# A change to a kernel

A Trainium2 kernel in Tile. Each change is traced through the code before it is run; then its result is given, and at the end why.

## The inputs

From the reference program:

~~~python
D_MODEL = 1024
BATCH = 1
SEQ = 512
DEPTH = 2
HEAD_DIM = 64
N_HEADS = D_MODEL // HEAD_DIM
BRANCH_WIDTH = N_HEADS * HEAD_DIM
N_MIXERS = 2
DILATED_PAIRS = ((128, 1), (512, 4), (2048, 16))
N_DIL_GROUPS = len(DILATED_PAIRS)
T5_BUCKETS = 32
T5_MAX_DISTANCE = 1024
GRID_W = 64
NA_ROWS = 8
NA_COLS = 16
NA_COL_BLOCK = 16
NA_SLAB = NA_COL_BLOCK + NA_COLS
RMS_EPS = 1e-6
NEG_INF = -1e30
N_A_LAYERS = (DEPTH + N_MIXERS - 1) // N_MIXERS
N_B_LAYERS = DEPTH // N_MIXERS
A_IN_COLS = N_DIL_GROUPS * 3 * BRANCH_WIDTH + BRANCH_WIDTH
B_IN_COLS = 4 * BRANCH_WIDTH
kernel_name = "hybrid_dilated_neighbourhood_encoder"
_drawn_inputs = setup_inputs
def setup_inputs(seed: int = 0) -> dict:
    key = jax.random.key(seed)
    ks = jax.random.split(key, 13)
    f32 = jnp.float32
    x = jax.random.normal(ks[0], (BATCH, SEQ, D_MODEL), f32)
    norm_gain = 1.0 + 0.02 * jax.random.normal(ks[1], (DEPTH, D_MODEL), f32)
    a_w_in = jax.random.normal(ks[2], (N_A_LAYERS, D_MODEL, A_IN_COLS), f32) * D_MODEL ** -0.5
    a_w_out = jax.random.normal(ks[3], (N_A_LAYERS, BRANCH_WIDTH, D_MODEL), f32) * BRANCH_WIDTH ** -0.5
    a_q_gain = 1.0 + 0.02 * jax.random.normal(ks[4], (N_A_LAYERS, N_DIL_GROUPS, HEAD_DIM), f32)
    a_k_gain = 1.0 + 0.02 * jax.random.normal(ks[5], (N_A_LAYERS, N_DIL_GROUPS, HEAD_DIM), f32)
    t5_bias = 0.1 * jax.random.normal(ks[6], (N_DIL_GROUPS * N_HEADS, T5_BUCKETS), f32)
    b_w_in = jax.random.normal(ks[7], (N_B_LAYERS, D_MODEL, B_IN_COLS), f32) * D_MODEL ** -0.5
    b_w_out = jax.random.normal(ks[8], (N_B_LAYERS, BRANCH_WIDTH, D_MODEL), f32) * BRANCH_WIDTH ** -0.5
    b_q_gain = 1.0 + 0.02 * jax.random.normal(ks[9], (N_B_LAYERS, HEAD_DIM), f32)
    b_k_gain = 1.0 + 0.02 * jax.random.normal(ks[10], (N_B_LAYERS, HEAD_DIM), f32)
    b_rpb = 0.1 * jax.random.normal(ks[11], (N_B_LAYERS, N_HEADS, 2 * NA_ROWS - 1, 2 * NA_COLS - 1), f32)
    return {"x": x, "norm_gain": norm_gain, "a_w_in": a_w_in, "a_w_out": a_w_out,
            "a_q_gain": a_q_gain, "a_k_gain": a_k_gain, "t5_bias": t5_bias,
            "b_w_in": b_w_in, "b_w_out": b_w_out, "b_q_gain": b_q_gain,
            "b_k_gain": b_k_gain, "b_rpb": b_rpb}
def setup_inputs(seed=0):
    import zlib
    import numpy as np
    out = dict(_drawn_inputs(seed))
    spreads = {}
    factors = {'norm_gain': 8.0,
     'a_q_gain': 8.0,
     'a_k_gain': 8.0,
     't5_bias': 8.0,
     'b_q_gain': 8.0,
     'b_k_gain': 8.0,
     'b_rpb': 7.248}
    for name, (base, spread) in spreads.items():
        noise = np.random.default_rng([zlib.crc32(name.encode()), seed]).standard_normal(out[name].shape)
        drawn = base * np.exp(spread * noise) if base else spread * noise
        out[name] = __import__('jax').numpy.asarray(drawn.astype(out[name].dtype))
    for name, factor in factors.items():
        out[name] = (out[name] * factor).astype(out[name].dtype)
    return out
~~~

## The kernel

This version passes the check below. Parts that the changes do not touch are left out, as marked.

~~~python
import math
from contextlib import ExitStack, contextmanager, nullcontext
from functools import partial
from itertools import chain, cycle, islice
import numpy as np
import concourse.bass as bass
import concourse.tile as tile
from concourse import mybir
from concourse.masks import make_identity
from concourse._compat import with_exitstack
F32 = mybir.dt.float32
F32R = mybir.dt.float32r
I32 = mybir.dt.int32
AF = mybir.ActivationFunctionType
ALU = mybir.AluOpType
AX = mybir.AxisListType
PSUM = bass.MemoryType.PSUM
DRAM = bass.MemoryType.DRAM
P = 128
S = 512
D = 1024
DH = 64
NHC = 8
KT = 8
EPS = 1e-6
SCALE = DH ** -0.5
BIG = 1e30
EXT = S + 64
H = S // 2
KH = KT // 2
SLOTS = 8
PB = 4
G = 24
UNIT = 0.375
A_HC = 1280 * KT
A_OUT = A_HC * NHC
B_IN = A_OUT + KT * D
B_MAIN = [("qk", 0), ("v", 0), ("g", 0), ("qk", 1), ("g", 1), ("g", 2), ("qk", 2),
          ("g", 3), ("qk", 3), ("v", 1), ("g", 4), ("g", 5), ("g", 6), ("g", 7)]
B_COLS = {"qk": 512, "v": 512, "g": P}
B_OUT = B_IN + 4 * D * KT
W_COLS = B_OUT + KT * D
# ... lines 43 to 54 left out
):
    nc = tc.nc
    ctx.enter_context(tc.manual_schedule(engines={mybir.EngineType.PE}))
    cp = ctx.enter_context(tc.tile_pool(name="cp", bufs=1))
    big = ctx.enter_context(tc.tile_pool(name="big", bufs=1))
    wp = ctx.enter_context(tc.tile_pool(name="wp", bufs=3))
    wk = ctx.enter_context(tc.tile_pool(name="wk", bufs=2))
    ps_acc = ctx.enter_context(tc.tile_pool(name="ps_acc", bufs=4, space=PSUM))
    ps_side = ctx.enter_context(tc.tile_pool(name="ps_side", bufs=4, space=PSUM))
    dr = ctx.enter_context(tc.tile_pool(name="dr", bufs=1, space=DRAM))
    held = [False]
    class Ordered:
        def __init__(self, engine):
            self.engine = engine
        def __getattr__(self, name):
            f = getattr(self.engine, name)
            def call(*args, **kw):
                m = f(*args, **kw)
                return tc.keep_in_program_order(m) if held[0] else m
            return call
    @contextmanager
    def in_order():
        was, held[0] = held[0], True
        yield
        held[0] = was
    vec, act, pol, syn = (Ordered(e) for e in (nc.vector, nc.scalar, nc.gpsimd, nc.sync))
    def sb(t, off, dims):
        return bass.AP(t.tensor, t.offset + off, [t.ap[0]] + dims)
# ... lines 83 to 92 left out
    def bank(name):
        return ps_side.tile([P, 512], F32, tag="side", name=name)
    ident = cp.tile([P, P], F32, name="ident")
    make_identity(nc, ident)
    ones = wp.tile([P, S], F32R, tag="wh", name="ones", bufs=6)
    vec.memset(ones.bitcast(F32), 1.0)
    one = cp.tile([P, 1], F32, name="one")
    vec.memset(one, 1.0)
    xm_d = dr.tile([P, KT, S], F32, name="xm_d")
    l0_d = dr.tile([16, 4, 400], F32, name="l0_d")
    l12_d = dr.tile([16, 512], F32, name="l12_d")
    lb_d = dr.tile([P, 376], F32, name="lb_d")
    gb_d = dr.tile([P, 248], F32, name="gb_d")
    y_d = dr.tile([P, NHC, S], F32, name="y_d")
    hn_h = big.tile([P, KT, S], F32R, name="hn_h")
    hn_l = big.tile([P, KT, S], F32R, name="hn_l")
    mix_h = big.tile([P, 4, 4, H], F32R, tag="yh", name="mix_h")
    mix_l = big.tile([P, 4, 4, H], F32R, tag="yl", name="mix_l")
    def unit(r, ss, n):
        v = wk.tile([P, 32], F32, tag="nv", name="nv", bufs=1)[:, :n]
        a = wk.tile([P, 32], F32, tag="na", name="na")[:, :n]
        vec.tensor_scalar(v, ss, 1.0 / DH, EPS, op0=ALU.mult, op1=ALU.add)
        vec.tensor_scalar(r.bitcast(I32), v.bitcast(I32), -0.5, float(0x5F3759DF), op0=ALU.mult, op1=ALU.add)
        vec.tensor_mul(a, r, r)
        vec.tensor_mul(a, a, v)
        vec.scalar_tensor_tensor(a, a, -10.0 / 3.0, a, op0=ALU.add, op1=ALU.mult)
        vec.scalar_tensor_tensor(r, a, 5.0, r, op0=ALU.add, op1=ALU.mult)
        vec.tensor_mul(a, r, r)
        vec.scalar_tensor_tensor(a, a, -0.5 * UNIT ** 2, v, op0=ALU.mult, op1=ALU.mult)
        vec.scalar_tensor_tensor(r, a, 1.5, r, op0=ALU.add, op1=ALU.mult)
    def rsqrt(eng, r, ss, n, scale):
        v = wk.tile([P, 32], F32, tag="nv", name="nv", bufs=1)
        a = wk.tile([P, 32], F32, tag="na", name="na")
# ... lines 126 to 139 left out
    def cast(raw, n):
        h = wp.tile([P, 512], F32R, tag="wh", name="wh", bufs=6)[:, :n]
        m = act.copy(h, raw)
        if len(rounded) <= KT:
            rounded.append(m.ins)
        return h, raw, n
    def rest(h, raw, n, eng):
        l = wp.tile([P, 512], F32R, tag="wl", name="wl", bufs=5)[:, :n]
        eng.tensor_sub(l, raw, h.bitcast(F32))
        return h, l
    class Raw:
        def __init__(self, off, cols):
            self.off, self.cols, self.first, self.last, self.tile = off, cols, None, None, None
        def used(self, at):
            self.first = at if self.first is None else min(self.first, at)
            self.last = at if self.last is None else max(self.last, at)
    class Plan:
        def __init__(self):
            self.jobs, self.raws, self.sums = [], [], {}
        def raw(self, off, cols=1024):
            self.raws.append(Raw(off, cols))
            return self.raws[-1]
        def use(self, raw, n):
            step = 384 if n == 384 else 512
            for c in range(0, raw.cols, step):
                raw.used(len(self.jobs))
                self.jobs.append((raw, c, step, min(n, step)))
        def plain(self, off, n, ks):
            per = 1024 // n
            for k in range(0, ks, per):
                m = min(per, ks - k)
                self.use(self.raw(off + k * n, m * n), n)
        def sum(self, at, dst, a, b, eng):
            for raw in (dst, a, b):
                raw.used(at)
            self.sums.setdefault(at, []).append(lambda: eng.tensor_add(home(dst), a.tile, b.tile))
        def add(self, at, dst, off):
            dst.used(at)
            src = lambda: w[:, off : off + dst.cols]
            self.sums.setdefault(at, []).append(
                lambda: pol.dma_start(dst.tile, src(), accum_op=ALU.add)
            )
# ... lines 182 to 197 left out
        def loads(self, ahead):
            at, free = {}, []
            for raw in sorted(self.raws, key=lambda r: r.first):
                due = max(0, raw.first - (0 if raw.off is None else ahead(raw)))
                if len(free) == SLOTS:
                    due = max(due, free.pop(0) + 1)
                assert due <= raw.first, (due, raw.first)
                free.append(raw.last + 1)
                free.sort()
                at.setdefault(due, []).append(raw)
            return at
    plan = Plan()
    for i in (1, 0):
        plan.plain(512 * KT * i, 512, KT)
    start_jobs = len(plan.jobs)
    for hc in range(1, NHC):
        plan.mixed(hc)
    plan.plain((NHC - 1) * A_HC + 1024 * KT, 128, KT)
    plan.plain((NHC - 1) * A_HC + 1152 * KT, 128, KT)
    mixed_jobs = len(plan.jobs)
    def outs(b):
        for n, ks in ((512, KT - 1), (384, KT - 1), (512, 1), (384, 1), (128, KT)):
            plan.plain(b, n, ks)
            b += n * ks
    outs(A_OUT)
    at_b = B_IN
    for kind, _ in B_MAIN:
        plan.plain(at_b, B_COLS[kind], KT)
        at_b += B_COLS[kind] * KT
    outs(B_OUT)
    def lead(raw):
        return 4 if raw.first < start_jobs else 12 if raw.first < mixed_jobs else 6
    behind, begun = [], []
    def home(raw):
        if raw.tile is None:
            raw.tile = wp.tile([P, 1024], F32, tag="wraw", name="wraw", bufs=SLOTS)
        return raw.tile
    def load(raw):
        home(raw)
        if raw.off is None:
            return
        dst, src = raw.tile[:, : raw.cols], w[:, raw.off : raw.off + raw.cols]
        if not begun:
            syn.dma_start(dst[:, :512], src[:, :512])
            begun.append(load_x(1, 2))
            dst, src = dst[:, 512:], src[:, 512:]
        syn.dma_start(dst, src)
        if behind:
            behind.pop()()
    def splitter(at):
        if at < start_jobs:
            return vec
        if at < mixed_jobs:
            pair, n = divmod(at - start_jobs, 32)
            return pol if (12 if pair else 16) <= n < (32 if pair else 28) and n % 3 else vec
        return pol if at * 2 % 5 < 2 else vec
    def splits():
        casts, queue, due = [], [], plan.loads(lead)
        for at, (raw, c, step, n) in enumerate(plan.jobs):
            for r in due.get(at, ()):
                load(r)
            for add in plan.sums.get(at, ()):
                add()
            casts.append(((*cast(raw.tile[:, c : c + step], step), splitter(at)), n))
            if len(casts) > 1:
                done, m = casts.pop(0)
                queue.append((*rest(*done), m))
            if len(queue) > 4:
                yield queue.pop(0)
        done, m = casts.pop(0)
        queue.append((*rest(*done), m))
        yield from queue
    def steps():
        for h, l, n in splits():
            for c in range(0, h.shape[1], n):
                yield h[:, c : c + n], l[:, c : c + n]
    clock = [0.0]
    stamp = {("qk", -1): 0, ("w", -1): 0}
    stamp |= {("yb", -i, "y"): 0 for i in (1, 2, 3)}
    def matmul(o, l, r, share=1, **kw):
        cols = max(r.free_size() / 2.4, l.free_size() / 1.2)
        clock[0] += (cols if r.dtype == F32R else r.free_size() * 4 / 2.4 * l.free_size() / P) / share
        nc.tensor.matmul(o, l, r, **kw)
    def transpose(o, i):
        clock[0] += 109
        nc.tensor.transpose(o, i, ident)
    def mm3(o, lh, ll, rh, rl, first, last, **kw):
        matmul(o, lh, rh, start=first, stop=False, **kw)
        matmul(o, lh, rl, start=False, stop=False, **kw)
        matmul(o, ll, rh, start=False, stop=last, **kw)
    def mm3_heads(os, lh, ll, rh, rl, last):
        for n, (l, r) in enumerate(((lh, rh), (lh, rl), (ll, rh))):
            for hd in range(2):
                hs = slice(64 * hd, 64 * hd + 64)
                matmul(os[hd], l(hs), r(hs), share=2, start=(n == 0), stop=(last and n == 2))
    timers = []
    def later_on(delay, job):
        timers.append((clock[0] + delay, job))
        timers.sort(key=lambda t: t[0])
    def tick(all_of=False):
        while timers and (all_of or timers[0][0] <= clock[0]):
            timers.pop(0)[1]()
    chores = []
    def chore(now):
        if now and chores and next(chores[0], "end") == "end":
            chores.pop(0)
    def product(acc, stat, open_, evac, guard=None):
        if open_:
            acc += [ps_acc.tile([P, 512], F32, tag="acc", name="acc") for _ in range(2)]
        for k in range(KH):
            chore(1 <= k < KH - 1)
# ... lines 309 to 311 left out
            for i in range(2):
                sh, sl = (t[:, P * i : P * i + P] for t in stat(k))
                mm3(acc[i], sh, sl, h, l, open_ and k == 0, k == KH - 1, skip_group_check=True)
                if k == KH - 1:
                    evac(i, acc[i])
                yield
    def project(stat_h, stat_l, n, evac, guard, need=None, after=None):
        acc = {i: ps_acc.tile([P, 512], F32, tag="acc", name="acc") for i in range(4)}
        both = 1 if need or after else 2
        for k0 in range(0, KT, both):
# ... lines 322 to 327 left out
            ws = [next(wsteps) for _ in ks]
            if need and not k0:
                h, l = ws[0]
                for n_, (s, m) in enumerate(((stat_h, h), (stat_h, l), (stat_l, h))):
# ... lines 332 to 335 left out
            for i in range(4):
                for k, (h, l) in zip(ks, ws):
# ... lines 338 to 340 left out
                    yield
                if i == 1 and both == 2:
                    chore(1 <= k0 < KT - 2)
            if after:
                yield "xn", k0
                after(k0)
    def project_t(acc):
        acc.append(ps_acc.tile([P, 512], F32, tag="acc", name="acc"))
        for k in range(KT):
            h, l = next(wsteps)
            mm3(acc[0], h, l, hn_h[:, k, :], hn_l[:, k, :], k == 0, k == KT - 1)
            yield
    def squares(v, ss, i, ns, on_act=True):
        sq = wk.tile([P, 512], F32, tag="sq", name="sq")[:, : ns * 64]
        if on_act:
            act.activation(sq, v, AF.Square)
        else:
            pol.tensor_mul(sq, v, v)
        def add():
            vec.tensor_reduce(
                ss[:, i * ns : (i + 1) * ns], sq.rearrange("p (a b) -> p a b", b=64), axis=AX.X, op=ALU.add
            )
        later_on(800, add) if held[0] else add()
    def squares_soon(*args):
        later_on(800, partial(squares, *args)) if held[0] else squares(*args)
    def head_norm(raw, ss, ns, first):
        rs = wk.tile([P, 32], F32, tag="rs", name="rs")
        unit(rs[:, : 4 * ns], ss[:, : 4 * ns], 4 * ns)
        def scale(i):
            if ns == 4 and first:
                for n in range(ns):
                    v = raw[:, i, 64 * n : 64 * n + 64]
                    act.activation(v, v, AF.Copy, scale=rs[:, i * ns + n : i * ns + n + 1])
                return
            by = rs[:, i * ns : (i + 1) * ns].unsqueeze(2).to_broadcast([P, ns, 64])
            v = raw[:, i, : ns * 64].rearrange("p (a b) -> p a b", b=64)
            return vec.tensor_mul(v, v, by)
        for i in range(4):
            later_on(600 + 1000 * i, partial(scale, i)) if held[0] else scale(i)
    def transpose4(raw, c):
        tp = bank("tp")
        for i in range(4):
            transpose(tp[:, i * P : (i + 1) * P], raw[:, i, c : c + P])
        return tp
    def by_class(t):
        return t.rearrange("p (t j r) -> p t j r", t=4, j=4)
    def by_place(t):
        return t.rearrange("p (t r j) -> p t j r", t=4, j=4)
    rs_n = cp.tile([P, 4], F32, name="rs_n")
    def spread():
        pa = bank("pa")
        for t in range(4):
            transpose(pa[:, P * t : P * t + P], rs_n[:, t : t + 1].to_broadcast([P, P]))
        return pa
    def row_scale(ssq):
        rsqrt(vec, rs_n, ssq, 4, 1.0 / D)
    xn = wk.tile([P, 4096 + G], F32, tag="pt", name="pt", bufs=1)
# ... lines 398 to 400 left out
    def load_x(k0, k1):
        a, b = (G + S * k0 if k0 else 0), G + S * k1
        syn.dma_start(xn[:, a:b], xt[:, a:b])
    warm = cp.tile([P, 1], F32, name="warm")
# ... lines 405 to 418 left out
    gk = cp.tile([P, 4], F32, name="gk")
# ... lines 420 to 423 left out
    def norm(layer, k, xk):
        g = ng[:, layer, k : k + 1]
        h, l = hn_h[:, k, :], hn_l[:, k, :]
        act.activation(h, xk, AF.Copy, scale=g)
        return vec.scalar_tensor_tensor(l, xk, g, h.bitcast(F32), op0=ALU.mult, op1=ALU.subtract)
    def square_a(k):
        if k == 0:
            st["ssq"] = wk.tile([P, S], F32, tag="eg", name="ssq", bufs=1)
        sq = wk.tile([P, 512], F32, tag="p", name="sqx", bufs=PB) if k else st["ssq"]
        with tc.issue_after(rounded[k + 1]):
            act.activation(sq, x_all[:, k, :], AF.Square)
        if k:
            vec.tensor_add(st["ssq"], st["ssq"], sq)
    def scale_x():
        pa = spread()
        for k in range(KT):
            xk = x_all[:, k, :]
            vec.scalar_tensor_tensor(xk, xk, ng[:, 0, k : k + 1], pa, op0=ALU.mult, op1=ALU.mult)
            stamp["xn", k] = 0
            yield 0
    def renorm(k):
        act.copy(hn_h[:, k, :], x_all[:, k, :])
        (pol if k % 2 else vec).tensor_sub(hn_l[:, k, :], x_all[:, k, :], hn_h[:, k, :].bitcast(F32))
    def mix():
        x11, x12, x21, x22 = (x_all[:, k : k + KH, t : t + H] for t in (0, H) for k in (0, KH))
        t = wk.tile([P, 2, KH, H], F32, tag="tr", name="mixed", bufs=1)
        a, b = t[:, 0], t[:, 1]
        def put(n, out, op, x, y, eng, wait=0):
            def split():
                with in_order():
                    eng.tensor_sub(mix_l[:, n], out, mix_h[:, n].bitcast(F32))
                stamp["mix", n] = 0
            with in_order():
                op(out, x, y)
                act.copy(mix_h[:, n], out)
            later_on(wait, split) if wait else split()
        yield "wait", ("first",), 500
        yield from first_out()
        yield 1500
# ... lines 463 to 471 left out
    def row_sums(ssq):
        pk = bank("pk")
        for t in range(4):
            matmul(pk[:, t : t + 1], ssq[:, P * t : P * t + P], one, start=True, stop=True)
        return pk[:, 0:4]
    def bias_lines():
        oh = wk.tile([32, 896], F32, tag="k12", name="oh", bufs=1)
        tc.keep_in_program_order(syn.dma_start(oh, onehot))
        t5 = wk.tile([32, 48], F32, tag="e0", name="t5", bufs=1)
        syn.dma_start(t5, t5t)
        mk = wk.tile([16, 896], F32, tag="q12", name="mk", bufs=1)
        syn.dma_start(mk, maskc)
        yield 1500
        ohr = wk.tile([32, 896], F32R, tag="e12", name="ohr", bufs=1)
        act.copy(ohr, oh)
        t5r = wk.tile([32, 2, 48], F32R, tag="sq", name="t5r")
# ... lines 488 to 501 left out
    def bias_rows():
        rp = wk.tile([P, 248], F32, tag="p", name="rp", bufs=PB)
        tc.keep_in_program_order(syn.dma_start(rp, rpb))
        def fill():
            vec.tensor_scalar(rp, rp, -1.0, None, op0=ALU.mult)
            lb = wk.tile([P, 376], F32, tag="p", name="lb", bufs=PB)
            vec.memset(lb, BIG)
            vec.tensor_copy(lb[:, 15 * 8 : 31 * 8], rp[:, 7 * 8 : 23 * 8])
            syn.dma_start(gb_d, rp)
            syn.dma_start(lb_d, lb)
        return fill
    st = {}
    rk = wk.tile([P, 4096], F32, tag="rawk", name="rawk", bufs=1)
    def part(n, cols=512):
        half = rk[:, 2048 * (n % 2) : 2048 * (n % 2) + 4 * cols]
        return half.rearrange("p (i c) -> p i c", i=4)
    def raw_q():
        return wk.tile([P, 4, 512], F32, tag="rawq", name="rawq", bufs=1)
    def sums():
        return wk.tile([P, 32], F32, tag="ss", name="ss", bufs=3)
    tile_of = lambda hn: lambda k, i: hn[:, k, P * i : P * (i + 1)]
    def project_qk(n, ns, key, hc, guard, first=False, **kw):
        box = []
        def evac(i, acc):
            if not box:
                box.append(raw_q() if key == "rawq" else part(0))
                box.append(sums())
                held[0] = held[0] or (key == "rawk" and hc == 0)
            raw, ss = box
            dst, src = raw[:, i, :], acc[:, :n]
            if first:
                act.copy(dst, src)
                return
            act.activation(dst, src, AF.Copy, scale=rs_n[:, i : i + 1])
            squares_soon(raw[:, i, : ns * 64], ss, i, ns)
        yield from project(tile_of(hn_h), tile_of(hn_l), n, evac, guard, **kw)
        raw, ss = box
        if first:
            st["first"] = raw, ss
            stamp["first",] = clock[0]
            return
        normed(raw, ss, ns, key, hc)
    def normed(raw, ss, ns, key, hc):
        def go():
            with in_order() if hc == 0 else nullcontext():
                head_norm(raw, ss, ns, hc == 0)
            st[key, hc] = raw
            stamp[key, hc] = clock[0]
        if (key, hc) == ("rawk", 0):
            later_on(4000, go)
        elif held[0]:
            later_on(2200, go)
        else:
            go()
    def first_out():
        raw, ss = st.pop("first")
        for i in range(4):
            t = raw[:, i, :]
            act.activation(t, t, AF.Copy, scale=rs_n[:, i : i + 1])
            squares(t, ss, i, 8)
            yield 0
        normed(raw, ss, 8, "rawq", 0)
    def gate_a(hc):
        acc = []
        yield from project_t(acc)
        gt = wk.tile([P, S], F32, tag="gt", name="gt", bufs=2)
        eg = wk.tile([P, S], F32, tag="eg", name="eg", bufs=1)
        if hc < NHC - 1:
            act.mul(gt, acc[0], 0.5)
        else:
            vec.tensor_scalar(gt, acc[0], 0.5, None, op0=ALU.mult)
        act.activation(eg, gt, AF.Tanh)
        gated(hc, gt, eg)
    def v0_a(hc, guard=None):
        acc = []
        yield from project_t(acc)
        yield guard
        vt = st["tail"][:, 1024:] if hc == NHC - 1 else wk.tile([P, 1024], F32, tag="q12", name="vt", bufs=1)
        act.copy(by_place(vt[:, 64:EXT]), by_class(acc[0]))
        act.copy(vt[:, 0:64], vt[:, EXT - 64 : EXT])
        st["vt", hc] = vt
        stamp["vt", hc] = clock[0]
    def main_a(hc):
        if hc == 0:
            yield from project_qk(512, 8, "rawq", hc, None, first=True, need="na")
            yield from project_qk(512, 4, "rawk", hc, ("rs", "a"), after=renorm)
            return
        kv, a, b, c, box = part(hc), [], [], [], [sums(), sums()]
        def new():
            if len(box) == 2:
                box.append(raw_q())
            return box[2]
        hn = lambda k0, t0: lambda k: (t[:, k0 + k, t0 : t0 + H] for t in (hn_h, hn_l))
        mixed = lambda n: lambda k: (t[:, n, k, :] for t in (mix_h, mix_l))
        def keep(i, acc):
            act.copy(kv[:, 2 + i, :], acc)
        def put11(i, acc):
            act.copy(kv[:, i, :], acc)
            squares_soon(kv[:, i, :256], box[0], i, 4)
        def put_v(i, acc):
            vec.tensor_sub(new()[:, 2 + i, :], acc, kv[:, 2 + i, :])
        def put_u(i, acc):
            vec.scalar_tensor_tensor(
                box[2][:, i, :], acc, -1.0, kv[:, 2 + i, :], op0=ALU.mult, op1=ALU.subtract
            )
        def put12(i, acc):
            t = box[2][:, i, :]
            vec.tensor_add(t, t, acc)
            squares_soon(t, box[1], i, 8)
        def put22(i, acc):
            t = box[2][:, 2 + i, :]
            vec.tensor_sub(t, t, acc)
            squares_soon(t, box[1], 2 + i, 8)
        def put21(i, acc):
            t = kv[:, 2 + i, :]
            vec.tensor_add(t, t, acc)
            squares_soon(t[:, :256], box[0], 2 + i, 4)
        yield from product(a, hn(0, 0), True, keep, ("w", hc - 2))
        yield from gate_a(hc - 1)
        yield from product(a, hn(KH, 0), False, put11)
        if hc > 1:
            yield from v0_a(hc - 1, ("scored", hc - 1))
        for n, acc, first, put in ((0, c, True, put_v), (1, b, True, put_u), (3, c, False, put12), (2, b, False, put22)):
            yield "mix", n
            yield from product(acc, mixed(n), first, put, ("q", hc - 1) if n == 0 else None)
        normed(box[2], box[1], 8, "rawq", hc)
        if hc == 1:
            yield from v0_a(hc - 1)
        stamp["border", hc] = clock[0]
        yield
        yield from product(b, hn(KH, H), False, put21)
        if hc == NHC - 1:
            st["y_h"] = big.tile([P, KT, S], F32R, tag="yh", name="y_h")
            st["y_l"] = big.tile([P, KT, S], F32R, tag="yl", name="y_l")
        normed(kv, box[0], 4, "rawk", hc)
        if hc == NHC - 1:
            yield ("back",)
            yield from v0_a(hc)
            yield from gate_a(hc)
    def k_a(hc):
        yield "wait", ("rawk", hc), 9000 if hc > 1 else 12000
        k12 = wk.tile([P, 2, 512], F32, tag="k12", name="k12", bufs=1)
        raw = st.pop(("rawk", hc))
        for g in range(2):
            tp = transpose4(raw, g * P)
            act.activation(k12[:, g, :], tp, AF.Copy, scale=gk[:, g + 1 : g + 2])
            yield
        st["k12", hc] = k12, raw[:, :, 256:]
    def q_a(hc):
        yield "wait", ("rawq", hc), (22000, 10500)[hc] if hc < 2 else 8000
        raw = st.pop(("rawq", hc))
        q0h = wk.tile([P, 512], F32R, tag="q0h", name="q0h", bufs=1)
        q0l = wk.tile([P, 512], F32R, tag="q0l", name="q0l", bufs=1)
        k0h = wk.tile([P, EXT], F32R, tag="k0h", name="k0h", bufs=1)
        k0l = wk.tile([P, EXT], F32R, tag="k0l", name="k0l", bufs=1)
        q12 = wk.tile([P, 2, 512], F32, tag="q12", name="q12", bufs=1)
# ... lines 658 to 676 left out
    def v_a(hc):
        yield "wait", ("vt", hc), 2500 if hc else 4500
        vt = st.pop(("vt", hc))
        tp = bank("tp")
        for i in range(4):
            transpose(tp[:, i * P : (i + 1) * P], vt[:, i * P : (i + 1) * P])
        st["v0"] = wk.tile([P, 2, 4, P], F32, tag="k12", name="v0", bufs=1)[:, 0]
        act.copy(st["v0"], tp.rearrange("p (i c) -> p i c", i=4))
        yield
    def put_k(parts, g):
        for dh, _, src in parts:
            act.activation(dh, src, AF.Copy, scale=gk[:, g : g + 1])
        for dh, dl, src in parts:
            vec.scalar_tensor_tensor(
                dl, src, gk[:, g : g + 1], dh.bitcast(F32), op0=ALU.mult, op1=ALU.subtract
            )
    def side_by_side(mms, outs=1, gaps=None):
        for i, (d, v, r) in enumerate(mms):
            if i and outs > 1 and i % 16 == 0:
                yield gaps[i // 16 - 1]
            for hd in range(2):
                hs = slice(64 * hd, 64 * hd + 64)
                matmul(d(hs), v(hs), r(hd), share=2 * outs if i < 32 and outs > 1 else 2,
                       start=i < outs, stop=i >= len(mms) - outs)
    def gated(hc, gt, eg, kind="gate"):
        st["gate", hc] = gt, silu(gt, eg)
        chores.append(st["gate", hc][1])
        stamp[kind, hc] = clock[0]
    def silu(gt, eg):
        for c in range(0, S, S // 2):
            g, e = gt[:, c : c + S // 2], eg[:, c : c + S // 2]
            i = vec.scalar_tensor_tensor(g, e, 1.0, g, op0=ALU.add, op1=ALU.mult)
            tc.keep_in_program_order(i)
            yield
    def normalise(pr, mn, on_act=True):
        vec.reciprocal(mn[:, 3:4], mn[:, 2:3])
        if not on_act:
            pol.tensor_scalar(pr, pr, mn[:, 3:4], None, op0=ALU.mult)
            return
        act.activation(pr, pr, AF.Copy, scale=mn[:, 3:4])
    def put_y(hc, o, last):
        gt, rest = st.pop(("gate", hc))
        for _ in rest:
            pass
        h, l = st["y_h"][:, hc, :], st["y_l"][:, hc, :]
        for grid, line in ((mid_rc, mid_o), (edge_rc, edge_o)):
            vec.tensor_mul(grid(gt), grid(gt), line(o))
        act.copy(h, gt)
        (vec if last else pol).tensor_sub(l, gt, h.bitcast(F32))
        stamp["yb", hc, "y"] = 0
    def weighed(hc, os):
        gt, rest = st.pop(("gate", hc))
        for _ in rest:
            pass
        for j in range(4):
            g = by_class(gt)[:, :, j]
            vec.tensor_mul(g, g, os[j][:, :P].rearrange("p (t r) -> p t r", t=4))
        return gt
    def y_back(hcs, tag):
        t = wk.tile([P, 4 * S], F32, tag=tag, name="yr", bufs=1)
        y = t[:, : len(hcs) * S].rearrange("p (n s) -> p n s", n=len(hcs))
        syn.dma_start(y, y_d[:, hcs[0] : hcs[-1] + 1, :])
        return t, y
    def y_split(t, hc):
        src = t.rearrange("p (t ja x) -> p x ja t", t=4, ja=8)
        h, l = (u[:, hc, :].rearrange("p (x ja t) -> p x ja t", x=16, ja=8) for u in (st["y_h"], st["y_l"]))
        with in_order():
            act.copy(h, src)
            pol.tensor_sub(l, src, h.bitcast(F32))
        stamp["ya", hc, "y"] = 0
    def bias_a(hc, spread=False):
        e0 = wk.tile([P, 2, 256], F32, tag="e0", name="e0", bufs=1)
        e12 = wk.tile([P, 4, 224], F32, tag="e12", name="e12", bufs=1)
        loads = []
        for hd in range(2):
            h = 2 * hc + hd
            loads.append((
                e0[:, hd, :],
                bass.AP(l0_d.tensor, l0_d.offset + h * 1600 + 127, [[400, 4], [-4, 32], [1, 256]]),
            ))
        for hd in range(2):
            h = 2 * hc + hd
            for g in range(2):
                loads.append((
                    e12[:, 2 * hd + g, :],
                    bass.AP(l12_d.tensor, l12_d.offset + h * 512 + 256 * g + 31, [[0, 4], [-1, 32], [1, 224]]),
                ))
        def load(dst, src):
            tc.keep_in_program_order(syn.dma_start(dst, src))
        for n, args in enumerate(loads):
            if spread and n > 1:
                later_on(5000 + 1200 * n, partial(load, *args))
            else:
                syn.dma_start(*args)
        return e0, e12
    def bias_b(hc):
        e = wk.tile([P, 2, 384], F32, tag="k12" if hc % 2 else "e12", name="eb", bufs=1)
# ... lines 774 to 785 left out
    class turner:
        def __init__(self, run):
            self.run, self.left = run, 4
            self.t = wk.tile([P, 2048], F32, tag="tr", name="tr", bufs=1)
        def put(self, src, n, off):
            dst = sb(self.t, off, [[32, n // P], [self.run, 4], [1, 32]])
            vec.transpose(dst, src[:, :n].rearrange("p (i b k) -> p i b k", b=4, k=32))
        def send(self, dst, wait, pace, key):
            run = self.run
            d = dr.tile([4, P, run], F32, tag="td", name="td", bufs=2)
            place = dst.rearrange("p (a x) -> p a x", a=4)
            def write(b):
                tc.keep_in_program_order(syn.dma_start(d[b], self.t[:, b * run : b * run + run]))
            def read(b):
                src = d[b].rearrange("(a k) x -> k a x", a=4)
                tc.keep_in_program_order(syn.dma_start(place[32 * b : 32 * b + 32], src))
                self.left -= 1
                if not self.left:
                    stamp[key] = clock[0]
# ... lines 805 to 807 left out
    def attn_a(hc):
# ... lines 809 to 816 left out
        def turn(hd, t, pr, n):
            dst = sb(pq, at(t, hd) + 256 * (4 - n), [[256, n], [1024, 4], [1, 32]])
            src = pr[:, 512 - P * n : 512]
            vec.transpose(dst, src.rearrange("p (i b k) -> p i b k", b=4, k=32))
        def move(n, queue, bs):
            if not t0:
                t0.append(wk.tile([P, 2048], F32, tag="tr", name="pt0", bufs=1))
            place = t0[0].rearrange("p (a x) -> p a x", a=4)
            for b in bs:
                a = (b + n) % 4
                src = pq[32 * a : 32 * a + 32, 1024 * b : 1024 * b + 512]
                tc.keep_in_program_order(queue.dma_start(place[32 * b : 32 * b + 32, a, :], src))
                moved.append(a)
            if len(moved) == 16:
                stamp["pt", hc] = clock[0]
        def moves():
            if hc:
                for n in range(4):
                    later_on(8000 + 2000 * n, partial(move, n, syn, range(4)))
                return
            for n in range(4):
                later_on(8000 + 1000 * n, partial(move, n, syn, (0, 2, 3) if n % 2 else (1, 3)))
            for i, (n, b) in enumerate(((0, 0), (0, 2), (1, 1), (2, 0), (2, 2), (3, 1))):
                later_on(12000 + 900 * i, partial(move, n, act, (b,)))
# ... lines 841 to 868 left out
        def minima(hd, t, lg, cs, n, pr=None):
            if pr is None:
                pr = wk.tile([P, 512], F32, tag="p", name="p", bufs=PB)
            mn = wk.tile([P, 4], F32, tag="mn", name="mn", bufs=4)
# ... lines 873 to 898 left out
        def exponents(row, mn):
            act.activation(row, row, AF.Exp, bias=mn[:, 1:2], scale=-1.0, accum_out=mn[:, 2:3])
        def turn_p(hd, t, pr):
            turn(hd, t, pr, 2)
            tp = bank("tp")[:, :256]
            for i in range(2):
                transpose(tp[:, i * P : (i + 1) * P], pr[:, i * P : (i + 1) * P])
            dst = sb(pq, at(t, hd), [[256, 2], [1024, 4], [1, 32]])
            vec.tensor_copy(dst, tp.rearrange("p (i a r) -> p i a r", i=2, a=4))
        def weigh(first=2200):
            os, v0 = [bank("o") for _ in range(4)], st.pop("v0")
            mms = []
            for g in range(2):
                for b in range(4):
                    for j in range(4):
                        own = slice(32 * j, 32 * j + 32)
                        c, d = P * g, 1024 * b + 256 * (2 + g)
                        mms.append((
                            lambda hs, j=j: os[j][hs, :P],
                            lambda hs, own=own, b=b, c=c: v12[own, b, c + hs.start : c + hs.stop],
                            lambda hd, own=own, d=d: pq[own, d + at(0, hd) : d + at(0, hd) + P],
                        ))
            for i in range(4):
                (ta, ia), (tb, ib) = ((i - 1, 1), (i, 0)) if i else ((0, 0), (3, 1))
                n, m = 32 * (tb - ta), 256 * (ib - ia) + 32 * (tb - ta)
                for a in range(4):
                    mms.append((
                        lambda hs, a=a, d=32 * ta, n=n: sb(os[a][hs], d, [[n, 2], [1, 32]]),
                        lambda hs, i=i: v0[:, i, hs],
                        lambda hd, d=run * a + 256 * ia + 32 * ta, m=m: sb(t0[0], d + 128 * hd, [[m, 2], [1, 32]]),
                    ))
            yield from side_by_side(mms, 4, (first, 2200))
            return os
        if last:
            rows = []
            def soft(n, tile_, room):
                pr, row, mn = minima(*tile_, room)
                rows.append((*tile_[:2], pr))
                later_on(1500, partial(exponents, row, mn))
                later_on(2900, partial(normalise, row, mn, n != 2 or room is None))
            for u in range(2):
                room = part(0)
                for n, tile_ in enumerate(scores(u)):
                    later_on(400 + 900 * n, partial(soft, n, tile_, room[:, n, :] if u else None))
                yield 5000
            for n in range(8):
                turn_p(*rows[n])
                yield 700
            stamp["ya", "last", "p"] = 0
            yield from v_a(hc)
            yield "wait", ("gate", hc), 500
            gt = weighed(hc, (yield from weigh()))
            held[0] = False
            stamp["ya", "turned"] = 0
            for c in range(4):
                src = gt.rearrange("p (t ja x) -> p x ja t", t=4, ja=8)[:, 4 * c : 4 * c + 4]
                h, l = (
                    t[:, hc, P * c : P * c + P].rearrange("p (x ja t) -> p x ja t", x=4, ja=8)
                    for t in (st["y_h"], st["y_l"])
                )
                act.copy(h, src)
# ... lines 960 to 962 left out
        def least(n, tile_):
            pr, row, mn = minima(*tile_)
            later_on(1500, partial(exponents, row, mn))
            later_on(2900, partial(normalise, row, mn))
            later_on(3900, partial(turn, *tile_[:2], pr, 4))
# ... lines 968 to 973 left out
            yield 8500
        fill = bias_rows() if hc == 2 else None
        yield from v_a(hc)
        yield "wait", ("pt", hc), 2500 if hc else 0
        if hc:
            st["e", hc + 1] = bias_a(hc + 1, True)
        if hc:
            yield "wait", ("border", hc + 1), 0
        yield "wait", ("gate", hc), 4000
        gt = weighed(hc, (yield from weigh((2200, 6000)[hc] if hc < 2 else 4800 if hc == NHC - 2 else 3300)))
        if not hc:
            st["e", hc + 1] = bias_a(hc + 1)
        if hc < NHC - 2:
            send = lambda: tc.keep_in_program_order(syn.dma_start(y_d[:, hc, :], gt))
            later_on(3000, send)
            stamp["w", hc] = 0
            yield
            if fill:
                later_on(1500, fill)
# ... lines 993 to 1002 left out
        for n in range(2, NHC - 2):
            later_on(2500 * n - 1000, partial(y_split, more[:, n - 2, :], n))
        later_on(14000, partial(y_split, gt, hc))
    def run(main, side):
        due, wait = [0.0], [None]
        def pump(until=None):
            while True:
                tick()
                if until is not None and until in stamp:
                    return
                if wait[0] is not None:
                    key, delay = wait[0]
                    if key not in stamp:
                        assert until is None, (key, until)
                        return
                    due[0] = max(due[0], stamp[key] + delay)
                    wait[0] = None
                if until is None and clock[0] < due[0]:
                    return
                v = next(side, "end")
                if v == "end":
                    assert until is None or until in stamp, until
                    return
                if isinstance(v, tuple):
                    wait[0] = v[1:]
                else:
                    due[0] = clock[0] + (next(gap[0]) if v is None else v)
        for m in main:
            if m is not None:
                pump(m)
            pump()
    gap = [cycle((1200,))]
    def out_product(key, sink):
        acc = {}
        def step(k, tiles):
            h, l = next(wsteps)
            for i, f in enumerate(tiles):
                c = slice(P * i, P * i + P)
                mm3(acc[f], h[:, c], l[:, c], st["y_h"][:, k, :], st["y_l"][:, k, :], k == 0, k == KT - 1)
                if k == KT - 1:
                    sink(f, acc[f])
                yield
        for f in range(4):
            acc[f] = ps_acc.tile([P, 512], F32, tag="acc", name="acc")
        for k in range(KT - 1):
            chore(True)
            yield key, k, "y"
            if key == "ya" and k == KT - 2:
                yield key, "last", "p"
            yield from step(k, range(4))
# ... lines 1053 to 1060 left out
        acc[7] = ps_acc.tile([P, 512], F32, tag="acc", name="acc")
        for k in range(KT):
            yield from step(k, (7,))
    def residual(src):
        xs = pq.rearrange("p (k t) -> p k t", k=KT)
        st["xr"] = [xs[:, f, :] for f in range(KT)]
        for f in range(0, KT, 2):
            syn.dma_start(xs[:, f : f + 2, :], src[:, f : f + 2, :])
            yield 1000
    def sink_a(f, acc):
        xk = st["xr"][f]
        tc.keep_in_program_order(vec.tensor_add(xk, xk, acc))
        syn.dma_start(xm_d[:, f, :], xk)
        for k in range(KT - 1) if f == KT - 2 else (f,) if f == KT - 1 else ():
            tc.keep_in_program_order(norm(1, k, st["xr"][k]))
        if f == 0:
            st["ssq"] = wk.tile([P, S], F32, tag="eg", name="ssq", bufs=1)
        stamp["x", f] = clock[0]
    def square_b(f):
        sq = wk.tile([P, 512], F32, tag="p", name="sqx", bufs=PB) if f else st["ssq"]
        tc.keep_in_program_order(act.activation(sq, st["xr"][f], AF.Square))
        if f:
            tc.keep_in_program_order(vec.tensor_add(st["ssq"], st["ssq"], sq))
    def sink_b(f, acc):
        xk = st["xr"][f]
        for c in range(0, S, H if f == KT - 1 else S):
            cs = slice(c, c + (H if f == KT - 1 else S))
            vec.tensor_add(xk[:, cs], xk[:, cs], acc[:, cs])
            (act if c else syn).dma_start(out[P * f : P * f + P, cs], xk[:, cs])
    def main_qk(n):
        raw, ss = part(n), sums()
        def evac(i, acc):
            act.activation(raw[:, i, :], acc, AF.Copy, scale=rs_n[:, i : i + 1])
            squares(raw[:, i, :], ss, i, 8)
        guard = ("qk", 2 * n - 3) if n else ("rs", "b")
        yield from project(tile_of(hn_h), tile_of(hn_l), 512, evac, guard)
        rs = wk.tile([P, 32], F32, tag="rs", name="rs")
        unit(rs, ss, 32)
        def scale(hc):
            h = 4 * (hc % 2)
            by = rs.rearrange("p (i h) -> p i h", i=4)[:, :, h : h + 4].unsqueeze(3).to_broadcast([P, 4, 4, 64])
            v = raw[:, :, 64 * h : 64 * h + 256]
            u = v.rearrange("p i (h c) -> p i h c", c=64)
            vec.tensor_mul(u, u, by)
            return v
        for hc in (2 * n, 2 * n + 1):
            st["raw", hc] = partial(scale, hc)
            stamp["raw", hc] = clock[0]
    def main_v(n):
        if not n:
            st["v"] = wk.tile([P, 4, 512], F32, tag="rawq", name="rawv", bufs=1)
        def evac(i, acc):
            act.activation(st["v"][:, i, :], acc, AF.Copy, scale=rs_n[:, i : i + 1])
        yield from project(tile_of(hn_h), tile_of(hn_l), 512, evac, ("yb", 3, "y") if n else None)
        stamp["v", n] = clock[0]
    def main_g(hc):
# ... lines 1117 to 1120 left out
        gt = wk.tile([P, S], F32, name="gt", **third)
        eg = wk.tile([P, S], F32, tag="eg", name="eg", bufs=1)
# ... lines 1123 to 1130 left out
    def weigh_b(hc):
        if far(hc):
            yield "wait", ("pt_b", hc), 2500
        yield "wait", ("v", hc // 4), 2500
        yield "wait", ("gate_b", hc), 2500
        put_y(hc, st.pop(("weigh", hc))(), hc == NHC - 1)
        yield
    def side_b(hc):
        if 1 <= hc < NHC - 1:
            st["e", hc + 1] = bias_b(hc + 1)
        if hc in (1, 3, 5, 6):
# ... lines 1142 to 1147 left out
        qh = wk.tile([P, 512], F32R, tag="q0h", name="qh", bufs=1)
        ql = wk.tile([P, 512], F32R, tag="q0l", name="ql", bufs=1)
        kh = wk.tile([P, EXT], F32R, tag="k0h", name="kh", bufs=1)[:, :S]
        kl = wk.tile([P, EXT], F32R, tag="k0l", name="kl", bufs=1)[:, :S]
# ... lines 1152 to 1181 left out
        def softmax(hd, u, lg):
            pr = wk.tile([P, 512], F32, tag="p", name="p", bufs=PB)
            for b in (2 * u, 2 * u + 1):
                mn = wk.tile([P, 4], F32, tag="mn", name="mn", bufs=4)
# ... lines 1186 to 1208 left out
        def turn_p(hd, u, pr):
            tp = bank("tp")
            n = 4 if u == 0 else 3
            for i in range(n):
                transpose(tp[:, i * P : (i + 1) * P], pr[:, i * P : (i + 1) * P])
            dst = sb(pt, at(0, hd, 4 * u), [[32, n], [448, 4], [1, 32]])
            vec.tensor_copy(dst, tp[:, : n * P].rearrange("p (i a r) -> p i a r", i=n, a=4))
        def weigh():
            o = bank("o")
            mms, c = [], P * (hc % 4)
            for d, n, m, i, a in (
                (64, 128, 0, 0, 0), (0, 64, 0, 6, 0), (192, 256, 2, 3, 0), (448, 64, 3, 6, 2),
                (64, 256, 1, 1, 0), (320, 128, 3, 5, 0),
            ):
                q = [[32, min(n // 32, 4)], [1, 32]]
                p = [[448, min(n // 32, 4)], [1, 32]]
                if n == 256:
                    q, p = [[P, 2]] + q, [[32, 2]] + p
                mms.append((
                    lambda hs, d=d, q=q: sb(o[hs], d, q),
                    lambda hs, m=m: st["v"][:, m, c + hs.start : c + hs.stop],
                    lambda hd, p=p, i=i, a=a: sb(pt, at(a, hd, i), p),
                ))
            for _ in side_by_side(mms):
                pass
            return o
# ... lines 1235 to 1241 left out
        def turn():
            for args in held:
                turn_p(*args)
                yield 800
        st["turn", hc], st["weigh", hc] = turn, weigh
    def main():
        for hc in range(NHC):
            held[0] = hc > 0
            yield from main_a(hc)
        yield from out_product("ya", sink_a)
        gap[0] = cycle((500, 500, 800))
        for hc in range(2):
            st["e", hc] = bias_b(hc)
        for kind, n in B_MAIN:
            yield from {"qk": main_qk, "v": main_v, "g": main_g}[kind](n)
        yield from out_product("yb", sink_b)
    def side():
# ... lines 1259 to 1275 left out
        for hc in range(NHC):
# ... lines 1277 to 1288 left out
        st["rs_half"] = wk.tile([P, 2, S], F32, tag="q12", name="rs_half", bufs=1)[:, 0]
        act.mul(st["rs_half"], spread(), 0.5)
        stamp["rs", "all"] = 0
        for hc in range(NHC - 2):
# ... lines 1293 to 1308 left out
def _bucket(rel):
    half, exact = 16, 8
    n = np.abs(rel)
    nf = np.maximum(n, 1).astype(np.float32)
    large = exact + (
        np.log(nf / np.float32(exact)) / np.float32(math.log(1024 / exact)) * np.float32(half - exact)
    ).astype(np.int32)
    large = np.minimum(large, half - 1)
    return np.where(rel > 0, half, 0) + np.where(n < exact, n, large)
def _constants():
    oh = np.zeros((32, 896), np.float32)
    mask = np.zeros((16, 896), np.float32)
    for base, n, mid, dil, step in ((0, 384, 191, 1, 1), (384, 256, 127, 4, 1), (640, 256, 127, 4, 4)):
        rel = np.arange(n) - mid
        ok = (np.abs(rel) <= 64 * step) & (rel % step == 0) & (np.arange(n) <= 2 * mid)
        oh[_bucket(rel * dil), base + np.arange(n)] = 1.0
        oh[:, base : base + n] *= ok
        mask[:, base : base + n] = np.where(ok, 0.0, BIG)
    return oh, mask
_GRID_ROWS = np.array([2 * t + a for a in range(2) for t in range(4)])
def _layout(x, norm_gain, a_w_in, a_w_out, a_q_gain, a_k_gain, t5_bias,
# ... lines 1330 to 1333 left out
    wb, wbo = f(b_w_in)[0].reshape(KT, P, -1), f(b_w_out)[0].reshape(KT, P, D)
    def outs(w):
        k = KT - 1
        blk = (w[:k, :, :512], w[:k, :, 512:896], w[k:, :, :512], w[k:, :, 512:896], w[:, :, 896:])
        return [b.transpose(1, 0, 2).reshape(P, -1) for b in blk]
    def cols(w, starts):
        blk = np.concatenate([w[:, :, s : s + P] for s in starts], axis=2)
        return blk.transpose(1, 0, 2).reshape(P, -1)
    parts = []
    for hc in range(NHC):
# ... lines 1344 to 1367 left out
_NAMES = ["xt", "xg", "w", "t5t", "rpb", "onehot", "maskc"]
def kernel(**inputs):
# ... lines 1370 to 1373 left out
    for name, a in zip(_NAMES, _layout(**inputs)):
        a = np.ascontiguousarray(a)
        arrays[f"in_{name}"] = a
        args.append(nc.dram_tensor(f"in_{name}", a.shape, mybir.dt.from_np(a.dtype), kind="ExternalInput").ap())
    args.append(nc.dram_tensor("out_0", (D, S), F32, kind="ExternalOutput").ap())
# ... lines 1379 to 1385 left out
~~~

## The check

Each version is built for the chip and then run in the instruction-level simulator with its race detector on. The run must end, and the outputs must be finite and agree with the reference within bounds. A version can fail by a data race, a semaphore race, a deadlock, NaN or inf, wrong values, a read of memory that it has not written, or a refusal by the build. The simulator fills memory that was never written with NaN and refuses most reads of bytes that still belong to an earlier tile. Tile gives a tile its slot at its first write; tiles of one tag take their slots in the order in which the code first writes them, while other ready work may be reordered; a deadlock over slots is found when the kernel is built.

## Change 1, to the kernel above

~~~diff
--- before.py
+++ after.py
@@ -586,10 +586,10 @@
             yield from project_qk(512, 8, "rawq", hc, None, first=True, need="na")
             yield from project_qk(512, 4, "rawk", hc, ("rs", "a"), after=renorm)
             return
-        kv, a, b, c, box = part(hc), [], [], [], [sums(), sums()]
+        kv, a, b, c, box = part(hc), [], [], [], [sums()]
         def new():
-            if len(box) == 2:
-                box.append(raw_q())
+            if len(box) == 1:
+                box.extend((sums(), raw_q()))
             return box[2]
         hn = lambda k0, t0: lambda k: (t[:, k0 + k, t0 : t0 + H] for t in (hn_h, hn_l))
         mixed = lambda n: lambda k: (t[:, n, k, :] for t in (mix_h, mix_l))
@@ -690,9 +690,9 @@
             vec.scalar_tensor_tensor(
                 dl, src, gk[:, g : g + 1], dh.bitcast(F32), op0=ALU.mult, op1=ALU.subtract
             )
-    def side_by_side(mms, outs=1, gaps=None):
+    def side_by_side(mms, outs=1, gaps=(0, 0)):
         for i, (d, v, r) in enumerate(mms):
-            if i and outs > 1 and i % 16 == 0:
+            if i and outs > 1 and i % 16 == 0 and gaps[i // 16 - 1]:
                 yield gaps[i // 16 - 1]
             for hd in range(2):
                 hs = slice(64 * hd, 64 * hd + 64)
@@ -905,7 +905,7 @@
                 transpose(tp[:, i * P : (i + 1) * P], pr[:, i * P : (i + 1) * P])
             dst = sb(pq, at(t, hd), [[256, 2], [1024, 4], [1, 32]])
             vec.tensor_copy(dst, tp.rearrange("p (i a r) -> p i a r", i=2, a=4))
-        def weigh(first=2200):
+        def weigh(gaps):
             os, v0 = [bank("o") for _ in range(4)], st.pop("v0")
             mms = []
             for g in range(2):
@@ -927,7 +927,7 @@
                         lambda hs, i=i: v0[:, i, hs],
                         lambda hd, d=run * a + 256 * ia + 32 * ta, m=m: sb(t0[0], d + 128 * hd, [[m, 2], [1, 32]]),
                     ))
-            yield from side_by_side(mms, 4, (first, 2200))
+            yield from side_by_side(mms, 4, gaps)
             return os
         if last:
             rows = []
@@ -947,7 +947,7 @@
             stamp["ya", "last", "p"] = 0
             yield from v_a(hc)
             yield "wait", ("gate", hc), 500
-            gt = weighed(hc, (yield from weigh()))
+            gt = weighed(hc, (yield from weigh((2200, 2200))))
             held[0] = False
             stamp["ya", "turned"] = 0
             for c in range(4):
@@ -980,7 +980,7 @@
         if hc:
             yield "wait", ("border", hc + 1), 0
         yield "wait", ("gate", hc), 4000
-        gt = weighed(hc, (yield from weigh((2200, 6000)[hc] if hc < 2 else 4800 if hc == NHC - 2 else 3300)))
+        gt = weighed(hc, (yield from weigh((0, 0) if hc else (2200, 2200))))
         if not hc:
             st["e", hc + 1] = bias_a(hc + 1)
         if hc < NHC - 2:
~~~

### Trace

1. The hunks, in diff order.
- `main_a`: `box` starts as `[sums()]`, and `new()` adds the second `sums()` tile together with `raw_q()`. Touches tag "ss" (bufs=3), tag "rawq" (bufs=1), indices `box[0..2]`.
- `side_by_side`: default `gaps=(0, 0)`; a zero gap skips the `yield`. Touches the interleave of side and main matmuls on the PE queue.
- `weigh`: the parameter becomes `gaps`.
- `weigh`: `gaps` is passed to `side_by_side` for 48 entries into four "side" banks.
- `last` branch: `weigh((2200, 2200))`.
- Ordinary branch: gaps `(2200, 2200)` for hc=0 and `(0, 0)` for hc=1..6. Moves in program order the reads of `os`, `pq`, `v0`, `v12`, `t0`, `gt`, and what follows (`send`, stamp `("w", hc)`).

2. Indices of `box`. Is `box[1]` or `box[2]` used before `new()` runs? The loop order is `put_v` (n=0), `put_u`, `put12`, `put22`. `put11` runs earlier and uses `box[0]` only. `put_v` at i=0 calls `new()`: length 1 becomes 3. At i=1 the length is 3 and nothing is added. `put12`, `put22` and `normed(box[2], box[1], ...)` come later and find both tiles, in the positions they had before.

3. Slots of "ss". The slot is given at the first write, so the moved `tile()` call alters nothing by itself. `box[0]` is first written by the `tensor_reduce` queued from `put11`, `box[1]` by the one queued from `put12`. That order is unchanged, and every column read by `unit` (16 for ns=4, 32 for ns=8) is still written by the four `squares` calls.

4. Unchanged callers. The `last` branch had `(first, 2200)` with `first=2200`, now `(2200, 2200)`: identical. hc=0 had `(2200, 6000)[0]`, also identical. `weigh()` in `side_b` has `outs=1`, so the gap test short-circuits. Only hc=1..6 differ.

5. Loop in `side_by_side` for hc≥1. `mms` has 2·4·4=32 entries plus 4·4=16. At i=16 `gaps[0]` is 0, at i=32 `gaps[1]` is 0: no yield. `start=i < outs` covers i=0..3, which are j=0..3, one per bank; hd=0 writes partitions 0-63, hd=1 partitions 64-127. The Trainium skill, "PSUM — Partial Sum Buffer", states that a first matmul clears bits over the bank for the quadrants it writes only, so the two heads do not clear each other. `stop` covers i=44..47, a=0..3. Flags are as before.

6. Timing by the kernel's clock. `matmul` adds `max(128/2.4, 64/1.2)·…`; for fp32 operands the first 32 entries add 128·4/2.4·64/128/8 ≈ 13 each, 64 matmuls ≈ 850. The last 32 matmuls add 64·4/2.4·0.5/2 ≈ 27 each, ≈ 850. The old pauses summed to 6000+2200=8200 (hc=1), 5500 (hc=2..5), 7000 (hc=6). All 96 matmuls, `weighed` and what follows are now traced inside one `next(side)`, that much earlier, and no `tick()` runs in between.

7. Does a read now precede its writer in program order?
- `t0[0]` (entries 32..47): written by `move`; `yield "wait", ("pt", hc), 2500` passes only after `len(moved) == 16`.
- `pq` blocks at `256 * (2 + g)`: written by `turn`, queued 3900 after each `least`. The moves come from timers at 8000 or more and read the same `pq`, and `yield 8500` stands before `v_a`. The call site of `moves()` is in left-out lines 968-973.
- `v0`: written in `v_a` before `weigh`.
- `v12`: from `k_a`, after `("wait", ("rawk", hc))`; columns 256 onward are final after `put11`/`put21`.
- `gt`: `weighed` drains `silu` with `for _ in rest`, after `("gate", hc)` is stamped.
Entries 0..15 already ran at this point; entries 16..47 read under the same waits.

8. Does an earlier stamp let main overwrite live data? `stamp["w", hc] = 0` guards `product(a, hn(0, 0), True, keep, ("w", hc - 2))`, whose `keep` writes `part(hc+2)`, the half of `rk` holding `v12`. The stamp is set after all 96 matmuls are traced, so Tile orders the ScalarE write after the PE reads. The stamp itself comes later than the reads in both versions.

9. PE row tiles in one bank. Entries 0..31 for `os[j]` use partitions `32*j..32*j+32`; entries 32..47 use all 128 partitions into the same banks. Before, a 2200 pause put main matmuls between i=31 and i=32. Now they are adjacent on the PE queue, and two PE writes get queue order only. Question: is this a bank conflict? i=31 writes `os[3]` from rows 96-127; i=32 writes `os[0]` from the full array; `os[3]` is next written at i=35, seven matmuls after the last 32-row write. The Trainium skill, "PSUM — Partial Sum Buffer", reports the collision for different row tiles of one tiling mode. Within the 32-row mode each row tile j keeps its own bank `os[j]`. The full-height matmul is another mode and occupies the same array rows. The Trainium skill, "TensorE: Matmul & The Clock Gate", states that matmuls start and end in program order and that weight loads overlap only with differing row groups. The accumulate at i≥32 therefore lands after the 32-row writes; this is the weakest closure, since no semaphore backs it.

10. Deadlock over slots. PE order is fixed by `manual_schedule`. The four `os` tiles take all four "side" slots at i=0..3, the same position as before. Their release needs only `weighed`'s `vec.tensor_mul`, now traced right after the matmuls, so the banks are held for a shorter span. The PE entries 32..47 wait on the `move` DMAs, which depend on `turn` and earlier-traced work, none on main matmuls traced later. `gt` depends on `gate_a(hc)`, whose matmuls precede the stamp. No cycle appears in the printed lines.

11. Timers displaced. `bias_a(hc + 1, True)` queues loads at 5000+1200·n, n=2..5, so up to 11000 after the call; `e12` is written only by those. With weigh 5500-8200 shorter, could `attn_a(hc+1)` read `e12` before them? Before that the side passes `k_a`: `("wait", ("rawk", hc+1), 9000)`. `weigh` starts after `("border", hc + 1)`, which follows the `bias_a` call; `rawk` is stamped after 24 further matmuls of about 213 (≈5100) plus 2200. That gives at least 16300 after the border against 11000. The order inside `side` and `scores` is in left-out lines. `send` fires 3000 after `weighed`; the next "gt" with bufs=2 that reuses its slot is `gate_a(hc+2)`, far later. For hc=6, `y_h`/`y_l` are created after `put21` of hc=7, about 5100 plus the side's matmul time past the border. The printed `y_split` timers start at 4000, behind left-out lines 993-1002. That the splits need those names is a possible exposure, but the printed lines do not show it failing.

12. Weighing. No printed line gives a certain fault. Possible ones, in order met: a trace-time or slot fault at hc=6 (step 11), then a race report at the i=31/32 boundary. The riskiest new access is the full-height accumulate into `os[a]` straight after the row-tiled writes, closed by `os[j]` being one bank per row tile and by PE program order. The version should pass.

Verdict before the run: it passes the check (chance of passing: 70 in 100).

### Result

The version read memory that it had not written, or went out of bounds.

~~~text
RuntimeError: Attempt to read data for sbuf tensor ss_1881 (id: 297) accessed memory that's potentially conflicting with
  - ss_881 (line 521, id: 153)
~~~

## Trying a fix

The read of `ss_1881` meets bytes still belonging to `ss_881`, an older `sums()` tile (line 521) in that slot of tag "ss": `unit` read unwritten columns. Say `put22` evacuates at T. `squares` falls due at T+800, `go` at T+2200. With gaps `(0, 0)`, `weigh` after the border advances the clock about 1700 without a `tick()`. `squares` then fires near T+1708 and sets `add` at T+2508; the next main step, near T+2348, runs `go` first. The moved `sums()` call is innocent. The repair must bound `add` from the evacuation, keeping zero gaps; `squares_soon` covers every such caller. The creation of `y_h` and `y_l` moves before the border, where `mix_h` and `mix_l` are finished.

~~~diff
--- before.py
+++ after.py
@@ -351,5 +351,5 @@
             mm3(acc[0], h, l, hn_h[:, k, :], hn_l[:, k, :], k == 0, k == KT - 1)
             yield
-    def squares(v, ss, i, ns, on_act=True):
+    def squares(v, ss, i, ns, on_act=True, at=None):
         sq = wk.tile([P, 512], F32, tag="sq", name="sq")[:, : ns * 64]
         if on_act:
@@ -361,7 +361,8 @@
                 ss[:, i * ns : (i + 1) * ns], sq.rearrange("p (a b) -> p a b", b=64), axis=AX.X, op=ALU.add
             )
-        later_on(800, add) if held[0] else add()
+        wait = 800 if at is None else min(800, at + 2100 - clock[0])
+        later_on(wait, add) if held[0] else add()
     def squares_soon(*args):
-        later_on(800, partial(squares, *args)) if held[0] else squares(*args)
+        later_on(800, partial(squares, *args, at=clock[0])) if held[0] else squares(*args)
     def head_norm(raw, ss, ns, first):
         rs = wk.tile([P, 32], F32, tag="rs", name="rs")
@@ -628,10 +629,10 @@
         if hc == 1:
             yield from v0_a(hc - 1)
+        if hc == NHC - 1:
+            st["y_h"] = big.tile([P, KT, S], F32R, tag="yh", name="y_h")
+            st["y_l"] = big.tile([P, KT, S], F32R, tag="yl", name="y_l")
         stamp["border", hc] = clock[0]
         yield
         yield from product(b, hn(KH, H), False, put21)
-        if hc == NHC - 1:
-            st["y_h"] = big.tile([P, KT, S], F32R, tag="yh", name="y_h")
-            st["y_l"] = big.tile([P, KT, S], F32R, tag="yl", name="y_l")
         normed(kv, box[0], 4, "rawk", hc)
         if hc == NHC - 1:
~~~

Each delayed `add` is due by its evacuation plus 2100, before any `go` at 2200 or later; a late one is sorted ahead of `go`, so all 16 or 32 columns are written first. No tile or slot is added. `y_h` and `y_l` are made after the last printed read of `mix_h` and `mix_l`. The remaining risk is a later timer in left-out lines, or the adjacent row-tiled and full-height matmuls, that the first fault hid. Chance of passing: 74 in 100.

The patched version passed the check.

The run confirms that bounding `add` cures the fault, with the zero gaps kept; the patched version was not run on a chip. A late `add` now follows its `squares` at once, giving up that pause. Moving `y_h` and `y_l` rests on left-out lines 993-1002; no run tested it alone.

## Why change 1 failed

The deciding rule is in the code: `later_on` dates a job from `clock[0]` at the call, so an `add` nested under `squares_soon` was dated from when `squares` fired, while `go` was dated from the call of `normed`.

In the passing kernel the `yield` at i=16 let a tick come after about 427, and the last `add` fell due near T+1867, ahead of `go`. A chip would be harmed: dependencies follow trace order, so `rs` would be computed from stale sums (not run).

The trace in hindsight. Step 3 went wrong: "every column read by `unit` ... is still written by the four `squares` calls" assumed the writes come before the read. Step 6 held the deciding facts, 850+850 and "no `tick()` runs in between". Step 11 then tested only the `bias_a`, `send` and `y_split` timers and never the ones main had pending.

The printed code showed it: `normed(box[2], box[1], ...)` stands just before `stamp["border", hc]`, which releases `weigh`. The chain 800+800 leaves 600 of slack against 2200, so the order can reverse whenever the first tick at or after T+800, where `squares` falls due, comes later than T+1400.

Step 12's "No printed line gives a certain fault" missed this, and its ranking was wrong. The patched version keeps one suspect named there, the adjacent i=31/32 matmuls, and passes; that settles nothing about the PSUM question on a chip. The other, the hc=6 timing, was altered by the early `y_h` and `y_l`, so the run does not show whether it was a fault.

To carry over. When a change removes yields from a generator in a kernel whose trace order is set by clock timers, add up the clock advance with no `tick()` and list every timer pending at that point, the other generator's included. Check chained delays (a timer that queues a timer) against the fixed delay of the job that reads their result.
